# A change to a kernel

A Trainium2 kernel in raw Bass. Each change is traced through the code before it is run; then its result is given, and at the end why.

## The inputs

From the reference program:

~~~python
D_MODEL = 1024
BATCH = 1
SEQ = 512
DEPTH = 1
DEC_BATCH = 8
DEC_SEQ = 8
PAST_LEN = 4096
PAGE_SIZE = 128
HG_HEADS = 8
HG_DK = D_MODEL // HG_HEADS
HG_DV = HG_DK
HG_WIDTH = HG_HEADS * HG_DK
HG_CHUNK = 32
NSA_HEADS = 16
NSA_HD = D_MODEL // NSA_HEADS
NSA_KV_HEADS = 4
NSA_GROUP = NSA_HEADS // NSA_KV_HEADS
NSA_WIDTH = NSA_HEADS * NSA_HD
KV_WIDTH = NSA_KV_HEADS * NSA_HD
N_NSA_BRANCH = 3
CMP_BLOCK = 32
SEL_BLOCK = 64
SEL_TOPK = 8
WINDOW = 512
Q_BLOCK = 128
SEL_Q_BLOCK = 64
FORCE_BONUS = 1.0e4
ATT_SCALE = NSA_HD ** -0.5
N_BRANCH = 2
D_FF = 2816
CONV_W = 3
EPS = 1e-6
NEG = -1e30
IN_SPLITS = (HG_WIDTH,) * 4 + (NSA_WIDTH,) + (KV_WIDTH,) * 6 + (NSA_HEADS * N_NSA_BRANCH, N_BRANCH * D_MODEL)
IN_COLS = sum(IN_SPLITS)
IN_OFFSETS = [int(o) for o in np.cumsum(IN_SPLITS)[:-1]]
kernel_name = 'hybrid_hgrn2_nsa_convffn_step'
_drawn_inputs = setup_inputs
def setup_inputs(seed: int = 0) -> dict:
    key = jax.random.key(seed)
    ks = jax.random.split(key, 24)
    f32 = jnp.float32
    n_pages = PAST_LEN // PAGE_SIZE
    n_used = DEC_BATCH * n_pages
    n_pool = (5 * n_used + 3) // 4
    wb = min(WINDOW, PAST_LEN)
    nrm = lambda k, shape, s: jax.random.normal(k, shape, f32) * s
    page_table = jax.random.permutation(ks[0], n_pool)[:n_used].reshape(DEC_BATCH, n_pages).astype(jnp.int32)
    return {
        'x_prompt': nrm(ks[1], (BATCH, SEQ, D_MODEL), 1.0),
        'x_sample': nrm(ks[2], (DEC_BATCH, DEC_SEQ, D_MODEL), 1.0),
        'cache_cmp_kv': nrm(ks[3], (DEPTH, n_pool, PAGE_SIZE, 2, NSA_KV_HEADS, NSA_HD), 1.0),
        'cache_sel_kv': nrm(ks[4], (DEPTH, n_pool, PAGE_SIZE, 2, NSA_KV_HEADS, NSA_HD), 1.0),
        'page_table': page_table,
        'state_win_kv': nrm(ks[5], (DEPTH, DEC_BATCH, wb, 2, NSA_KV_HEADS, NSA_HD), 1.0),
        'state_hgrn': nrm(ks[6], (DEPTH, DEC_BATCH, HG_HEADS, HG_DK, HG_DV), 0.5),
        'state_conv': nrm(ks[7], (DEPTH, DEC_BATCH, CONV_W - 1, 2 * D_FF), 1.0),
        'w_in': nrm(ks[8], (DEPTH, D_MODEL, IN_COLS), D_MODEL ** -0.5),
        'hg_lb_logits': nrm(ks[9], (DEPTH + 1, HG_WIDTH), 0.1),
        'hg_norm_g': 1.0 + nrm(ks[10], (DEPTH, HG_DV), 0.05),
        'w_out': nrm(ks[11], (DEPTH, D_MODEL, D_MODEL), D_MODEL ** -0.5),
        'w_up': nrm(ks[12], (DEPTH, D_MODEL, 2 * D_FF), D_MODEL ** -0.5),
        'conv_w': nrm(ks[13], (DEPTH, CONV_W, 2 * D_FF), 0.5),
        'conv_b': nrm(ks[14], (DEPTH, 2 * D_FF), 0.01),
        'w_down': nrm(ks[15], (DEPTH, D_FF, D_MODEL), D_FF ** -0.5),
        'g_pre_mix': 1.0 + nrm(ks[16], (DEPTH, D_MODEL), 0.05),
        'g_post_mix': 1.0 + nrm(ks[17], (DEPTH, D_MODEL), 0.05),
        'g_pre_ffn': 1.0 + nrm(ks[18], (DEPTH, D_MODEL), 0.05),
        'g_post_ffn': 1.0 + nrm(ks[19], (DEPTH, D_MODEL), 0.05),
    }
def setup_inputs(seed=0):
    import zlib
    import numpy as np
    out = dict(_drawn_inputs(seed))
    spreads = {}
    factors = {'conv_b': 6.082}
    for name, (base, spread) in spreads.items():
        noise = np.random.default_rng([zlib.crc32(name.encode()), seed]).standard_normal(out[name].shape)
        drawn = base * np.exp(spread * noise) if base else spread * noise
        out[name] = __import__('jax').numpy.asarray(drawn.astype(out[name].dtype))
    for name, factor in factors.items():
        out[name] = (out[name] * factor).astype(out[name].dtype)
    return out
~~~

## The kernel

This version passes the check below. Parts that the changes do not touch are left out, as marked.

~~~python
import numpy as np
import concourse.bass as bass
from concourse import mybir
from contextlib import ExitStack
F32 = mybir.dt.float32
BF16 = mybir.dt.bfloat16
U32 = mybir.dt.uint32
I32 = mybir.dt.int32
ALU = mybir.AluOpType
ACT = mybir.ActivationFunctionType
AX = mybir.AxisListType
P = 128
D = 1024
T = 512
SB = 8
ST = 8
S = SB * ST
N = T + S
NHF = N // 2
KD = D // P
PT = T // P
TT = PT + 1
TR = [P] * PT + [S]
HH = 8
CH = 32
NCH = T // CH
CPT = P // CH
NH, G, R, HD = 16, 4, 4, 64
KV = G * HD
BR = 3
CB = 32
PB = T // CB
NPG = 32
SELB = 64
NSB = NPG * P // SELB
WIN = 512
FF = 2816
NF = FF // P
EPS = 1e-6
NEG = -1.0e30
BONUS = 1.0e4
SCALE = HD ** -0.5
WB = 256
O_HQ, O_HF, O_HI, O_HG, O_NQ, O_KV = 0, D, 2 * D, 3 * D, 4 * D, 5 * D
O_NG = O_KV + 6 * KV
O_MG = O_NG + NH * BR
C_KS, C_VS, C_KW, C_VW = 2 * KV, 3 * KV, 4 * KV, 5 * KV
NSLOT = 4
U_KV = 4 * HH
U_KT = U_KV + 18
U_CM = U_KT + 4
U_NQ = U_CM + 1
U_NG = U_NQ + 8
U_MG = U_NG + 1
U_UP = U_MG + 16
B_KV = 4 * HH
B_NQ = B_KV + 6
B_NG = B_NQ + 4
B_MG = B_NG + 1
B_WO = B_MG + 8
B_UP = B_WO + 4
B_DN = B_UP + NF
DN_T = [(0, 4), (4, 4), (8, 4), (12, 4), (16, 4), (20, 2)]
PGC = 4
NPC = NPG // PGC
NC = NPC + 2
LAG = NC + 6
K_POOL = (0, 1, 2)
KAHEAD, VAHEAD = 4, 3
NKR, NVR = 6, 5
def wait(eng, semaphore, value):
    if value > 0:
        eng.wait_ge(semaphore, value)
def build(nc, x_p, x_s, cache_c, cache_s, ptab, win_kv, st_hg, st_cv, w_in, lb_lg, hg_g, w_out, w_up,
# ... lines 75 to 77 left out
    with ctx:
        def sb(name, shape, dt=F32):
            return ctx.enter_context(nc.sbuf_tensor(name, shape, dt))
        def sem(name):
            return ctx.enter_context(nc.semaphore(name))
# ... lines 83 to 116 left out
        q8f = sb("q8f", [P, 1])
        pidx = sb("pidx", [P, SB, 8], U32)
        gate = sb("gate", [P, TT, NH * BR])
        gateq = sb("gateq", [P, SB, BR])
# ... lines 121 to 127 left out
        M = 48892
        mem = sb("mem", [P, M])
        at = [0]
        def view(n, start=None):
            a = at[0] if start is None else start
            at[0] = a + n
            assert at[0] <= M, (at[0], M)
            return mem[:, a:a + n]
        hT = view(KD * N).rearrange("p (k n) -> p k n", n=N)
        a_ohg = at[0]
        ohg = view(KD * N).rearrange("p (k n) -> p k n", n=N)
        wring = view(NSLOT * KD * WB)
        wslot = [wring[:, s * KD * WB:(s + 1) * KD * WB] for s in range(NSLOT)]
        cmt = view(SB * 2 * KV).rearrange("p (b c) -> p b c", c=2 * KV)
        a_kvt = at[0]
        kvt = view(TT * 6 * KV).rearrange("p (i c) -> p i c", c=6 * KV)
        a_r = at[0]
        CROW = 4 * 2 * KV
        cring = [view(CROW, a_kvt + i * CROW) for i in range(3)]
        cpart = view(2 * KV)
        at[0] = a_r
        qb, gb, eb, rb, fb, xb = [[view(N) for _ in range(2)] for _ in range(6)]
        vt = [view(TT * P).rearrange("p (i c) -> p i c", c=P) for _ in range(2)]
        vm = [view(CPT * P).rearrange("p (c v) -> p c v", v=P) for _ in range(PT)]
        vms = view(SB * P).rearrange("p (b v) -> p b v", v=P)
        att = view(T).rearrange("p (i t) -> p i t", t=P)
        att_s = view(S)
        ktok = view(T).rearrange("p (i t) -> p i t", t=P)
        ktok_s = view(P)
        dec = [view(NCH + SB) for _ in range(2)]
        st = view((NCH + 1) * P).rearrange("p (c v) -> p c v", v=P)
        s0s = [view(SB * P).rearrange("p (b v) -> p b v", v=P) for _ in range(2)]
        s1s = view(SB * P).rearrange("p (b v) -> p b v", v=P)
        at[0] = a_r
        xt = [view(D) for _ in range(2)]
        xn = [view(D) for _ in range(2)]
        junk = view(D)
        crow = view(4 * P).rearrange("p (a c) -> p a c", c=P)
        ptb, ptc = view(SB * NPG).bitcast(I32), view(SB * NPG)
        at[0] = a_r
        onsa = view(KD * N).rearrange("p (k n) -> p k n", n=N)
        kT = view(4 * N).rearrange("p (b g n) -> p b g n", b=2, g=2)
        kcz = view(4 * PB).rearrange("p (g e c) -> p g e c", g=2, e=2)
        qbd = view(SB * 2 * S).rearrange("p (b g q) -> p b g q", b=SB, g=2)
        a_vcz = at[0]
        vcz = view(G * R * HD).rearrange("p (g r d) -> p g r d", g=G, r=R)
        a_d = at[0]
        nqT = view(KD * N).rearrange("p (k n) -> p k n", n=N)
        pr = [view(T) for _ in range(4)]
# ... lines 177 to 179 left out
        pcT = [view(T).rearrange("p (g t) -> p g t", t=P) for _ in range(2)]
        at[0] = a_d
        SELW = NPG * P + S
        SCW = SELW + WIN + S
        sc = [view(SCW), None]
        nr = NSLOT * KD * WB // (PGC * KV)
        ering = [wring[:, s * PGC * KV:(s + 1) * PGC * KV].rearrange("p (g c) -> p g c", c=KV)
                 for s in [(B_MG % NSLOT * (nr // NSLOT) + i) % nr for i in range(nr)]]
        ering += [view(PGC * KV).rearrange("p (g c) -> p g c", c=KV) for _ in range(NKR + NVR - len(ering))]
        kTs = [view(2 * PGC * P).rearrange("p (g n) -> p g n", g=2) for _ in range(2)]
        pTs = [view(PGC * P).rearrange("p (j q) -> p j q", q=P)]
# ... lines 191 to 196 left out
        at[0] = a_vcz
# ... lines 198 to 202 left out
        at[0] = a_x1
# ... lines 204 to 209 left out
        at[0] = a_r + KD * N
        mgb = [view(N) for _ in range(2)]
        junk2 = view(D)
        at[0] = a_f
        gT = view(NF * N).rearrange("p (j n) -> p j n", n=N)
        EXS = 2 + T
        EXT = EXS + SB * (ST + 2)
        ext = [[view(EXT) for _ in range(2)] for _ in range(2)]
        CVW = EXT - 2
# ... lines 219 to 221 left out
        NCO = 2 + 2 * SB
# ... lines 223 to 227 left out
        ps = ctx.enter_context(nc.psum_tensor("ps", [P, 8, 512], F32))
# ... lines 229 to 234 left out
        x_in = [sem("x_in0"), sem("x_in1")]
        rs_ok = sem("rs_ok")
        xn_ok = sem("xn_ok")
        xtr_ok = sem("xtr_ok")
        hT_ok = sem("hT_ok")
        w_in_s = [sem(f"w_in{i}") for i in range(NSLOT)]
        dnb_ok = sem("dnb_ok")
        proj = sem("proj")
        qg_ok = sem("qg_ok")
        cm_ok = sem("cm_ok")
        up_ok = sem("up_ok")
        ssum_ok = sem("ssum_ok")
        a_dn = sem("a_dn")
        v_dn = sem("v_dn")
        idx_ok = sem("idx_ok")
        cg_in = [sem(f"cg_in{i}") for i in range(3)]
        cg_used = sem("cg_used")
        ef_ok = sem("ef_ok")
        lf_ok = sem("lf_ok")
        d_ok = sem("d_ok")
        ex_ok = sem("ex_ok")
        eq_ok = sem("eq_ok")
        kq_ok = sem("kq_ok")
        vt_ok = sem("vt_ok")
        s0_in = [sem("s0_in0"), sem("s0_in1")]
        ktr_ok = sem("ktr_ok")
        ktok_ok = sem("ktok_ok")
        at_ok = sem("at_ok")
        att_ok = sem("att_ok")
        vm_ok = sem("vm_ok")
        u_ok = sem("u_ok")
# ... lines 266 to 342 left out
        gate_d = nc.dram_tensor("gate_scratch", (S, NH * BR), F32, kind="Internal").ap()
        cache_rows = cache_c.rearrange("l n (q r) h g d -> (l n q) (r h g d)", r=4)
# ... lines 345 to 352 left out
        def xrows(i):
            return xp2[i * P:(i + 1) * P, :] if i < PT else xs2
# ... lines 355 to 386 left out
        B_ALL = B_DN + 2 * len(DN_T)
# ... lines 388 to 391 left out
        def pu(u):
            return ps[:, 2 * (u % 2):2 * (u % 2) + 2, 0:NHF]
        def halves(v):
            return v.rearrange("p (a n) -> p a n", a=2)
# ... lines 396 to 415 left out
        UNITS = [(i, h + e, br) for i in range(PT) for h in range(0, NH, 2) for br in range(2) for e in range(2)]
        NU = len(UNITS)
        TLAG, VLAG = 4, 7
        NP = 5
        PIECES = [[(2 * 512 * k, 1024)] for k in range(4)] + [[(NPG * P, S), (SELW, WIN + S)]]
        def lands(ring, pages, window):
            n = []
            for kq in range(SB * (NPC + 1)):
                n.append((n[kq - ring] if kq >= ring else 0) + 16 * (pages if kq % (NPC + 1) < NPC else window))
            return n
        kland, gland = lands(NKR, PGC - len(K_POOL), 1), lands(NKR, len(K_POOL), 0)
        vland = lands(NVR, PGC, 1)
        def v_used(kq):
            bb, cc = divmod(kq - NVR, NPC + 1)
            return NC * bb + cc + 1
        NCST = 30
        WSEQ = [("wo", 0)] + [x for i in range(1, TT) for x in (("wo", i), ("tr", i - 1))] + [("tr", TT - 1)]
        def head(h):
            gp, e, r = h // 8, (h // 4) % 2, h % 4
            return gp, e, gp * 4 + r
        @block.sync
        def _(sp):
# ... lines 438 to 447 left out
            def weights(b):
                if b >= NSLOT:
                    sp.wait_ge(*block_used(b - NSLOT))
                for dst, src in wcols(b):
                    sp.dma_start(dst, src).then_inc(w_in_s[b % NSLOT], 16)
# ... lines 453 to 474 left out
            K_SP = [j for j in range(PGC) if j not in K_POOL]
# ... lines 476 to 518 left out
            sp.wait_ge(kvo_out, 16 * (5 + SB))
            sp.wait_ge(hgo_out, 32 * HH)
            sp.wait_ge(win_out, 16 * SB)
        @block.gpsimd
        def _(pool):
            g = nc.gpsimd
            done = [0]
            def c(ins):
                ins.then_inc(const, 1)
                done[0] += 1
# ... lines 529 to 532 left out
            c(g.iota(q4i[:, :], [[0, 1]], base=0, channel_multiplier=2))
            pool.wait_ge(const, done[0])
            def sel(v, pattern, base, mult, fill, op=ALU.is_ge):
                c(g.affine_select(out=v, in_=v, pattern=pattern, compare_op=op, fill=fill, base=base,
                                  channel_multiplier=mult))
# ... lines 538 to 546 left out
            sel(c16[:, 0, :], [[-1, ST]], 0, 1, NEG)
            sel(c16[:, 1, :], [[1, ST]], -1, -1, NEG)
            pool.wait_ge(const, done[0])
            sel(hmask[:, :].rearrange("p (c t) -> p c t", t=CH), [[-CH, CPT], [0, CH]], 0, 1, 0.0)
            sel(hmask_s[:, :].rearrange("p (c t) -> p c t", t=ST), [[-ST, SB], [0, ST]], 0, 1, 0.0)
            sel(cmask[:, :], [[CH, CPT]], CH - 1, -1, 0.0)
            sel(cmask_s[:, :], [[ST, SB]], ST - 1, -1, 0.0)
            assert done[0] == NCST, done[0]
            pool.wait_ge(idx_ok, 1)
            gathers = [0]
            def gather(n):
                for _ in range(n):
                    k = gathers[0]
                    if k == SB * 8:
                        return
                    wait(pool, cg_used, k - 2)
                    b, q = divmod(k, 8)
                    pool.indirect_dma_start(cring[k % 3], None, cache_rows,
                                            bass.IndirectOffsetOnAxis(pidx[:, b, q:q + 1], 0)).then_inc(cg_in[k % 3], 16)
                    gathers[0] += 1
            gather(3)
            for h in range(HH + 1):
                if h < HH:
                    wait(pool, ohg_ok, h - 1)
                    pool.dma_start(s0s[h % 2], st_hg[0, :, h, :, :].rearrange("b k v -> k b v")).then_inc(s0_in[h % 2], 16)
                if h > 0:
                    o = h - 1
                    vo = vt[o % 2]
                    pool.wait_ge(vt_ok, o + 1)
                    for i in range(PT):
                        if o:
                            pool.wait_ge(u_ok, 6 * (o - 1) + i + 1)
                        g.tensor_tensor(vm[i], vo[:, i, :].unsqueeze(1).to_broadcast([P, CPT, P]),
                                        cmask[:, :].unsqueeze(2).to_broadcast([P, CPT, P]), ALU.mult).then_inc(vm_ok, 1)
                    wait(pool, u_ok, 6 * o)
                    g.tensor_tensor(vms[0:S], vo[0:S, PT, :].unsqueeze(1).to_broadcast([S, SB, P]),
                                    cmask_s[:, :].unsqueeze(2).to_broadcast([S, SB, P]), ALU.mult).then_inc(vm_ok, 1)
                    if h < HH:
                        gather(4)
                    pool.wait_ge(st_ok, 5 * h)
                    pool.dma_start(hgo_p[0, 0, o, :, :], st[:, NCH, :]).then_inc(hgo_out, 16)
                    pool.dma_start(hgo_s[0, :, o, :, :].rearrange("b k v -> k b v"), s1s).then_inc(hgo_out, 16)
                if h < HH:
                    gather(8 - 4 * (h > 0))
            for b in range(SB):
                pool.dma_start(win_s[0, b, 0:WIN - ST].rearrange("w h g d -> w (h g d)"),
                               win_kv[0, b, ST:WIN].rearrange("w h g d -> w (h g d)")).then_inc(win_out, 16)
            def e_gather(kq):
                b, c = divmod(kq, NPC + 1)
                for j in K_POOL:
                    i = b * NPG + c * PGC + j
                    pool.indirect_dma_start(kring[kq % NKR][:, j, :], None, pool_rows,
                                            bass.IndirectOffsetOnAxis(sidx[:, i:i + 1], 0)).then_inc(pg_g[kq % NKR], 16)
            pool.wait_ge(proj, U_NG + 1)
            for kq in range(KAHEAD):
                e_gather(kq)
            for n, (i, h, br) in enumerate(UNITS):
                if n % 2:
                    continue
                pool.wait_ge(cf_ok, n + 1)
                v = pr[n % 4][:, 0:(i + 1) * P]
                g.tensor_scalar(v, v, ssm[:, n % 4:n % 4 + 1], gate[:, i, BR * h + 1 + br:BR * h + 2 + br], ALU.mult, ALU.mult)\
                    .then_inc(pn_ok[0], 1)
            pool.wait_ge(pv_ok, NU)
            pool.wait_ge(qbd_ok, 1)
            for s in range(NC * SB + LAG):
                b, c = divmod(s + KAHEAD, NC)
                if b < SB and c < NPC:
                    kq = b * (NPC + 1) + c
                    if kq >= KAHEAD:
                        wait(pool, ek_ok, kq - NKR + 1)
                        e_gather(kq)
            for j in range(NF):
                pool.wait_ge(ext_ok, j + 1)
                wait(pool, cot_ok, j - 1)
                for a in range(2):
                    e, o = ext[j % 2][a], cog[j % 2][:, a * NCO:(a + 1) * NCO]
# ... lines 624 to 628 left out
        def _(act):
            a = nc.scalar
            n_a = [0]
            def link(ins):
                ins.then_inc(a_dn, 1)
                n_a[0] += 1
                act.wait_ge(a_dn, n_a[0])
# ... lines 636 to 640 left out
            def factor(rows, ss, rs):
                link(a.activation(rs, ss, ACT.Ln, scale=1.0 / D, bias=epsc[0:rows]))
                a.activation(rs, rs, ACT.Exp, scale=-0.5).then_inc(rs_ok, 1)
# ... lines 644 to 649 left out
            def unit(u):
                act.wait_ge(proj, u + 1)
            def h_sig(h, k, buf):
                u = 4 * h + k
                unit(u)
                if k == 0:
                    wait(act, ohg_ok, h - 1)
                a.activation(halves(buf[h % 2]), pu(u), ACT.Sigmoid).then_inc(eq_ok, 1)
            def h_ef(h):
                u = 4 * h + 1
                unit(u)
                a.activation(halves(rb[h % 2]), pu(u), ACT.Sigmoid)
                a.activation(halves(eb[h % 2]), pu(u), ACT.Sigmoid, scale=-1.0).then_inc(ef_ok, 1)
            def h_lf(h):
                act.wait_ge(ef_ok, h + 1)
                a.activation(fb[h % 2], rb[h % 2], ACT.Ln, scale=oml[:, h:h + 1], bias=lb[:, h:h + 1]).then_inc(lf_ok, 1)
            def h_v(h):
                u = 4 * h + 2
                unit(u)
                b0 = 2 * (u % 2)
                a.activation(vt[h % 2][:, 0:PT, :], ps[:, b0, :].rearrange("p (i c) -> p i c", c=P), ACT.Copy)
                a.activation(vt[h % 2][0:S, PT, :], ps[0:S, b0 + 1, 0:P], ACT.Copy).then_inc(vt_ok, 1)
            def h_exps(h):
                act.wait_ge(d_ok, h + 1)
                x, f, r = xb[h % 2], fb[h % 2], rb[h % 2]
                link(a.activation(x, f, ACT.Exp))
                a.activation(f, f, ACT.Exp, scale=-1.0)
                a.activation(r, r, ACT.Exp).then_inc(ex_ok, 1)
            def h_ktok(h):
                act.wait_ge(ktr_ok, h + 1)
                a.activation(ktok, ps[:, 4, :].rearrange("p (i t) -> p i t", t=P), ACT.Copy)
                act.wait_ge(at_ok, h + 1)
                a.activation(ktok_s[0:S, :], ps[0:S, 6, 0:P], ACT.Copy).then_inc(ktok_ok, 1)
            def h_osq(h):
                act.wait_ge(o_ok, h + 1)
                a.activation(fb[h % 2][:, 0:T], ps[:, 7, :], ACT.Square)
                a.activation(fb[h % 2][:, T:N], ps[:, 6, 192:192 + S], ACT.Square).then_inc(osq_ok, 1)
            def h_rs(h):
                act.wait_ge(oss_ok, h + 1)
                act.wait_ge(kq_ok, h + 1)
                q = qb[h % 2]
                link(a.activation(halves(q), ps[:, 4:6, 0:NHF], ACT.Ln, scale=1.0 / P, bias=epsc[:, :]))
                a.activation(q, q, ACT.Exp, scale=-0.5).then_inc(ors_ok, 1)
            def kv_rows(u):
                b, k = divmod(u - U_KV, 3)
                unit(u)
                c0 = b * KV
                if k < 2:
                    ins = a.activation(kvt[:, 2 * k:2 * k + 2, c0:c0 + KV], ps[:, 2 * (u % 2):2 * (u % 2) + 2, 0:KV], ACT.Copy)
                else:
                    ins = a.activation(kvt[0:S, PT, c0:c0 + KV], ps[0:S, 2 * (u % 2), 0:KV], ACT.Copy)
                ins.then_inc(kv_ok, 1)
            for h in range(HH + 1):
                new, old = h < HH, h > 0
                if old:
                    h_sig(h - 1, 3, gb)
                if new:
                    h_sig(h, 0, qb)
                else:
                    act.wait_ge(cg_used, SB * 8)
                    kv_rows(U_KV)
                if old:
                    h_ktok(h - 1)
                if new:
                    h_ef(h)
                    h_lf(h)
                    h_v(h)
                    h_exps(h)
                else:
                    kv_rows(U_KV + 1)
                    kv_rows(U_KV + 2)
                if old:
                    h_osq(h - 1)
                if not new:
                    kv_rows(U_KV + 3)
                if old:
                    h_rs(h - 1)
            for u in range(U_KV + 4, U_KT):
                kv_rows(u)
            act.wait_ge(kv_ok, U_KT - U_KV)
            for k, (op, os) in enumerate(((cmp_p, cmp_s), (sel_p, sel_s), (win_p, None))):
                c0 = 2 * KV * k
                act.dma_start(op[0, 0].rearrange("(i p) h g d -> p i (h g d)", p=P), kvt[:, 0:PT, c0:c0 + 2 * KV]).then_inc(kvo_out, 16)
                if os is not None:
                    act.dma_start(os[0].rearrange("b t h g d -> (b t) (h g d)"), kvt[0:S, PT, c0:c0 + 2 * KV]).then_inc(kvo_out, 16)
            for b in range(SB):
                act.dma_start(win_s[0, b, WIN - ST:WIN].rearrange("w h g d -> w (h g d)"),
                              kvt[b * ST:(b + 1) * ST, PT, C_KW:C_KW + 2 * KV]).then_inc(kvo_out, 16)
            act.wait_ge(ohg_ok, HH)
            act.wait_ge(hgo_out, 32 * HH)
            for u in range(U_KT, U_CM):
                br, gp = divmod(u - U_KT, 2)
# ... lines 742 to 751 left out
            def c_exp(i):
                act.wait_ge(cms_ok, i + 1)
                a.activation(pcw, pcw, ACT.Exp).then_inc(cex_ok, 1)
            def c_evac(i):
                act.wait_ge(cpt_ok, i + 1)
                if i >= 2:
                    act.wait_ge(pv_ok, (i - 1) * NU // PT)
                a.activation(pcT[i % 2], ps[:, 7, :].rearrange("p (g t) -> p g t", t=P), ACT.Copy).then_inc(cpT_ok, 1)
# ... lines 760 to 779 left out
            def e_c2(b):
                act.wait_ge(c1_ok, b + 1)
                a.activation(kcs, cbank[:, 0:2 * P].rearrange("p (g n) -> p g n", g=2), ACT.Copy, scale=1.0 / CB).then_inc(c2_ok, 1)
            def e_c5(b):
                act.wait_ge(c4_ok, b + 1)
                a.activation(psm, cbank[:, 256:384], ACT.Exp, bias=cst2[:, 0:1], accum_out=cst2[:, 1:2]).then_inc(c5_ok, 1)
            def e_c7(b):
                act.wait_ge(c7_ok, b + 1)
                if b >= 2:
                    act.wait_ge(epv_ok, NC * (b - 2) + 1)
                a.activation(pscT[b % 2], cbank[:, 384:512], ACT.Copy).then_inc(c10_ok, 1)
            def e_exp(b, ks):
                for k in ks:
                    if k == 0:
                        act.wait_ge(enm_ok, b + 1)
                    for q, (o, n) in enumerate(PIECES[k]):
                        v = sc[b % 2][:, o:o + n]
                        ins = a.activation(v, v, ACT.Exp, bias=est[:, b % 2, 12 + (q > 0):13 + (q > 0)],
                                           accum_out=est[:, b % 2, 14 + k + (q > 0):15 + k + (q > 0)])
                if 4 in ks:
                    ins.then_inc(eex_ok, 1)
# ... lines 801 to 853 left out
            def f_out(j):
                act.wait_ge(cot_ok, j + 1)
                a.activation(cvo.rearrange("p (a c) -> p a c", a=2)[:, :, j * P:(j + 1) * P],
                             ps[0:NCO, 6 + j % 2, 0:2 * P].rearrange("p (a c) -> p a c", a=2), ACT.Copy).then_inc(cvo_ok, 1)
# ... lines 858 to 891 left out
        def _(dve):
            v = nc.vector
            n_v = [0]
            def mark(ins):
                ins.then_inc(v_dn, 1)
                n_v[0] += 1
            def link(ins):
                mark(ins)
                dve.wait_ge(v_dn, n_v[0])
# ... lines 901 to 930 left out
            dve.wait_ge(actc, 1)
            link(v.tensor_tensor(lbt[:, 0, :], lbt[:, 1, :], lbt[:, 2, :], ALU.add))
            link(v.reciprocal(lbt[:, 0, :], lbt[:, 0, :]))
            link(v.tensor_tensor(lb[:, :], lbt[:, 1, :], lbt[:, 0, :], ALU.mult))
            link(v.tensor_scalar(oml[:, :], lb[:, :], -1.0, 1.0, ALU.mult, ALU.add))
            dve.wait_ge(econst, 2)
            link(v.tensor_copy(pen8[:, :, :], ps[:, 6, 0:2 * ST].rearrange("p (a t) -> p a t", a=2)))
# ... lines 938 to 940 left out
            def norm_tile(i):
                n = TR[i]
                dve.wait_ge(rs_ok, i + 1)
                wait(dve, xtr_ok, i - 1)
                v.tensor_scalar(xn[i % 2][0:n, :], xt[i % 2][0:n, :], st_rs[0:n, 0, i:i + 1], None, ALU.mult).then_inc(xn_ok, 1)
            def tile_out(i, pairn, gcol, count):
                n = TR[i]
                dve.wait_ge(xtr_ok, count)
                src = ps[:, 2 * pairn:2 * pairn + 2, :].rearrange("p a (k n) -> p (a k) n", n=P)[:, :, 0:n]
                v.tensor_tensor(hT[:, :, i * P:i * P + n], src, par[:, gcol:gcol + 8].unsqueeze(2).to_broadcast([P, KD, n]),
                                ALU.mult).then_inc(hT_ok, 1)
            norm_tile(0)
            for i in range(TT):
                if i + 1 < TT:
                    norm_tile(i + 1)
                tile_out(i, i % 2, 0, i + 1)
            mark(v.memset(att, 0.0))
            mark(v.memset(att_s, 0.0))
            sums = [0]
            def rowsum(n):
                for _ in range(n):
                    k = sums[0]
                    if k == SB * 8:
                        return
                    b, q = divmod(k, 8)
                    dve.wait_ge(cg_in[k % 3], 16 * (k // 3 + 1))
                    out = cmt[:, b, :] if q == 0 else cpart
                    ins = v.tensor_reduce(out, cring[k % 3].rearrange("p (r c) -> p c r", r=4), AX.X, ALU.add)
                    ins.then_inc(cg_used, 1)
                    dve.wait_ge(cg_used, k + 1)
                    if q:
                        link(v.tensor_tensor(cmt[:, b, :], cmt[:, b, :], cpart, ALU.add))
                    sums[0] += 1
            def prep2(h):
                r, f = rb[h % 2], fb[h % 2]
                dve.wait_ge(lf_ok, h + 1)
                link(v.tensor_tensor_scan(r, scanm[:, :], f, 0.0, ALU.mult, ALU.add))
                for (o, m, c, t) in ((0, T, NCH, CH), (T, S, SB, ST)):
                    rv = r[:, o:o + m].rearrange("p (c t) -> p c t", t=t)
                    ins = v.tensor_tensor(f[:, o:o + m].rearrange("p (c t) -> p c t", t=t), rv,
                                          rv[:, :, t - 1:t].to_broadcast([P, c, t]), ALU.subtract)
                ins.then_inc(d_ok, 1)
            def silu(h, k, buf, count):
                u = 4 * h + k
                b = buf[h % 2]
                dve.wait_ge(eq_ok, count)
                v.tensor_tensor(halves(b), pu(u), halves(b), ALU.mult).then_inc(qg_ok, 1)
            def kq(h):
                q, e, r, f, x = qb[h % 2], eb[h % 2], rb[h % 2], fb[h % 2], xb[h % 2]
                dve.wait_ge(ex_ok, h + 1)
                dve.wait_ge(qg_ok, 2 * h + 1)
                for (o, m, t, k, n) in ((0, T, CH, 0, NCH), (T, S, ST, NCH, SB)):
                    mark(v.tensor_copy(dec[h % 2][:, k:k + n], r[:, o:o + m].rearrange("p (c t) -> p c t", t=t)[:, :, t - 1]))
                dve.wait_ge(v_dn, n_v[0])
                v.scalar_tensor_tensor(e, e, oml[:, h:h + 1], f, ALU.mult, ALU.mult)
                v.tensor_tensor(x, x, q, ALU.mult)
                v.tensor_tensor(r, r, q, ALU.mult).then_inc(kq_ok, 1)
            def masked(h):
                dve.wait_ge(at_ok, h + 1)
                v.copy_predicated(att, hmask[:, :].bitcast(U32).unsqueeze(1).to_broadcast([P, PT, P]),
                                  ps[:, 5, :].rearrange("p (i t) -> p i t", t=P))
                dve.wait_ge(ktok_ok, h + 1)
                v.copy_predicated(att_s[0:S, :], hmask_s[:, :].bitcast(U32), ps[0:S, 6, 128:128 + S]).then_inc(att_ok, 1)
            def states(h):
                d = dec[h % 2]
                wait(dve, hgo_out, 32 * h)
                for i in range(PT):
                    dve.wait_ge(u_ok, 6 * h + i + 1)
                    for c in range(CPT):
                        k = i * CPT + c
                        up = ps[:, 4 + i % 2, c * P:(c + 1) * P]
                        if k == 0:
                            ins = v.tensor_copy(st[:, 1, :], up)
                        else:
                            ins = v.scalar_tensor_tensor(st[:, k + 1, :], st[:, k, :], d[:, k:k + 1], up, ALU.mult, ALU.add)
                        if c < CPT - 1:
                            link(ins)
                    ins.then_inc(st_ok, 1)
                    dve.wait_ge(st_ok, 5 * h + i + 1)
                dve.wait_ge(s0_in[h % 2], 16 * (h // 2 + 1))
                for b in range(SB):
                    if b % 4 == 0:
                        dve.wait_ge(u_ok, 6 * h + 5 + b // 4)
                    ins = v.scalar_tensor_tensor(s1s[:, b, :], s0s[h % 2][:, b, :], d[:, NCH + b:NCH + b + 1],
                                                 ps[:, 4 + b // 4, (b % 4) * P:(b % 4 + 1) * P], ALU.mult, ALU.add)
                ins.then_inc(st_ok, 1)
            def head_out(h):
                q = qb[h % 2]
                dve.wait_ge(ors_ok, h + 1)
                dve.wait_ge(qg_ok, 2 * h + 2)
                v.scalar_tensor_tensor(q[:, 0:T], ps[:, 7, :], par[:, 32:33], q[:, 0:T], ALU.mult, ALU.mult)
                link(v.scalar_tensor_tensor(q[:, T:N], ps[:, 6, 192:192 + S], par[:, 32:33], q[:, T:N], ALU.mult, ALU.mult))
                v.tensor_tensor(ohg[:, h, :], q, gb[h % 2], ALU.mult).then_inc(ohg_ok, 1)
            for h in range(HH + 1):
                new, old = h < HH, h > 0
                if old:
                    silu(h - 1, 3, gb, 2 * h)
                if new:
                    silu(h, 0, qb, 2 * h + 1)
                if old:
                    masked(h - 1)
                if new:
                    rowsum(2)
                if old:
                    states(h - 1)
                if new:
                    prep2(h)
                    rowsum(3)
                    kq(h)
                    rowsum(3)
                if old:
                    head_out(h - 1)
            dve.wait_ge(ohg_ok, HH)
            dve.wait_ge(hgo_out, 32 * HH)
            mark(v.memset(kcz, 0.0))
            link(v.memset(vcz, 0.0))
            dve.wait_ge(proj, U_CM + 1)
            b0 = 2 * (U_CM % 2)
            for e in range(2):
                v.tensor_copy(kcz[64 * e:64 * e + 64, :, e, :], ps[64 * e:64 * e + 64, b0, 0:2 * PB].rearrange("p (g c) -> p g c", g=2))
            for r in range(R):
                ins = v.tensor_copy(vcz[CB * r:CB * r + CB, :, r, :], ps[CB * r:CB * r + CB, b0 + 1, 0:KV].rearrange("p (g d) -> p g d", g=G))
            ins.then_inc(cm_ok, 1)
            link(v.memset(qbd, 0.0))
            dve.wait_ge(nq_ok, 8)
            for gp in range(2):
                for e in range(2):
                    for r in range(R):
# ... lines 1069 to 1074 left out
            def c_scores(i):
                wait(dve, cpr_ok, i)
                dve.wait_ge(csc_ok, i + 1)
                for gp in range(2):
                    mark(v.tensor_tensor(pcw[:, 8 * gp:8 * gp + 8, :].rearrange("p (e r) c -> p e r c", e=2),
                                         ps[:, 7, gp * P:(gp + 1) * P].rearrange("p (r e c) -> p e r c", r=R, e=2),
                                         cpen[:, i:i + 1, :].unsqueeze(1).to_broadcast([P, 2, R, PB]), ALU.add))
                dve.wait_ge(v_dn, n_v[0])
                link(v.tensor_reduce(cst1[:, 0, :], pcw, AX.X, ALU.max))
                v.tensor_tensor(pcw, pcw, cst1[:, 0, :].unsqueeze(2).to_broadcast([P, NH, PB]), ALU.subtract).then_inc(cms_ok, 1)
            def c_probs(i):
                dve.wait_ge(cex_ok, i + 1)
                link(v.tensor_tensor(pcw, pcw, cm01[:, i:i + 1, :].to_broadcast([P, NH, PB]), ALU.mult))
                link(v.tensor_reduce(cst1[:, 1, :], pcw, AX.X, ALU.add))
                link(v.tensor_scalar(cst1[:, 1, :], cst1[:, 1, :], 1e-30, None, ALU.max))
                link(v.reciprocal(cst1[:, 1, :], cst1[:, 1, :]))
                link(v.tensor_tensor(cst1[:, 2, :], cst1[:, 1, :], gv[:, i, :, 0], ALU.mult))
                wait(dve, cpt_ok, i)
                v.tensor_tensor(pcm[:, :, 0:PB], pcw, cst1[:, 2, :].unsqueeze(2).to_broadcast([P, NH, PB]), ALU.mult).then_inc(cpr_ok, 1)
            def pair_out(k):
                i, hp = divmod(k, NH // 2)
                dve.wait_ge(pv_ok, 4 * (k + 1))
                v.tensor_copy(onsa[:, hp, i * P:(i + 1) * P], ps[:, 5 + k % 2, 0:P]).then_inc(on_ok, 1)
# ... lines 1098 to 1100 left out
            for n in range(NU + VLAG + 1):
                if n < NU:
                    i, h, br = UNITS[n]
                    dve.wait_ge(sc_ok, n + 1)
                    wait(dve, p_ok, n - 3)
                    v.tensor_reduce(nmx[:, n % 4:n % 4 + 1], ps[:, n % 3, 0:(i + 1) * P], AX.X, ALU.max, negate=True).then_inc(nm_ok, 1)
                m = n - 2
                if 0 <= m < NU:
# ... lines 1109 to 1123 left out
            def e_c4(b):
                dve.wait_ge(c3_ok, b + 1)
                v.tensor_reduce(cst2[:, 0:1], cbank[:, 256:384], AX.X, ALU.max, negate=True).then_inc(c4_ok, 1)
            def e_c6(b):
                dve.wait_ge(c5_ok, b + 1)
                link(v.reciprocal(cst2[:, 2:3], cst2[:, 1:2]))
                link(v.tensor_scalar(psm, psm, cst2[:, 2:3], None, ALU.mult))
                wait(dve, c7_ok, b)
                v.tensor_scalar(psg, psm, gateq[:, b, 0:1], 1.0 / CB, ALU.mult, ALU.mult)
                pv2 = psm.rearrange("p (s c) -> p s c", c=2)
                v.tensor_tensor(pair, pv2[:, :, 0], pv2[:, :, 1], ALU.add).then_inc(c6_ok, 1)
            def e_c8(b):
                q = G * ST
                dve.wait_ge(c7_ok, b + 1)
                dve.wait_ge(c10_ok, b + 1)
                wait(dve, c9_ok, b)
                v.memset(imp[0:q, NSB:NSB + 1], BONUS)
                v.tensor_copy(imp[0:q, 1:NSB], cbank[0:q, 1:NSB])
                link(v.tensor_scalar(imp[0:q, 0:1], cbank[0:q, 0:1], BONUS, None, ALU.add))
                link(v.max(out=est[0:q, 0, 24:32], in_=imp[0:q, :]))
                link(v.match_replace(out=imr[0:q, :], in_to_replace=est[0:q, 0, 24:32], in_values=imp[0:q, :], imm_value=-1.0))
                link(v.tensor_tensor(pen32[0:q, :], imr[0:q, :], imp[0:q, :], ALU.is_equal))
                v.tensor_scalar(pen32[0:q, :], pen32[0:q, :], NEG, None, ALU.mult).then_inc(c8_ok, 1)
            def e_c10(b):
                dve.wait_ge(c9_ok, b + 1)
                v.tensor_copy(penq[b % 2], cbank[:, 64:64 + NSB + 1]).then_inc(pq_ok, 1)
                dve.wait_ge(pq_ok, b + 1)
            def e_scale(b, pieces):
                for k in pieces:
                    for q, (a, n) in enumerate(PIECES[k]):
                        x = sc[b % 2][:, a:a + n]
                        ins = v.tensor_scalar(x, x, est[:, b % 2, 20 + (q > 0):21 + (q > 0)], None, ALU.mult)
                    ins.then_inc(epn_ok, 1)
            def e_out(b):
                dve.wait_ge(epv_ok, NC * (b + 1))
                for g in range(G):
                    q = R * ST
                    ins = v.tensor_copy(osb[q * g:q * g + q, b, :], obank[q * g:q * g + q, HD * (g % 2):HD * (g % 2) + HD])
                ins.then_inc(eo_ok, 1)
# ... lines 1163 to 1169 left out
            for s in range(NC * SB + LAG + 1):
# ... lines 1171 to 1175 left out
                if b < SB:
# ... lines 1177 to 1182 left out
                    if c < NPC:
                        link(v.tensor_tensor(w[:, c * 512:(c + 1) * 512].rearrange("p (s k) -> p s k", k=SELB),
                                             bank.rearrange("p (s k) -> p s k", k=SELB),
                                             penq[b % 2][:, 8 * c:8 * c + 8].unsqueeze(2).to_broadcast([P, 8, SELB]), ALU.add))
                        v.tensor_reduce(x[:, c:c + 1], w[:, c * 512:(c + 1) * 512], AX.X, ALU.max).then_inc(esc_ok, 1)
                    elif c == NPC:
                        v.tensor_tensor(w[:, SELW:SELW + ST], bank[:, 0:ST], pen8[:, 1, :], ALU.add)
                        link(v.tensor_copy(w[:, SELW + ST:SELW + WIN], bank[:, ST:WIN]))
                        v.tensor_reduce(x[:, 10:11], w[:, SELW:SELW + WIN], AX.X, ALU.max).then_inc(esc_ok, 1)
                    else:
                        mark(v.tensor_tensor(w[:, NPG * P:SELW], bank[:, 0:S], pnew[:, b, :], ALU.add))
                        link(v.tensor_tensor(w[:, SELW + WIN:SCW], bank[:, S:2 * S], pnew[:, b, :], ALU.add))
                        mark(v.tensor_reduce(x[:, 8:9], w[:, NPG * P:SELW], AX.X, ALU.max))
                        v.tensor_reduce(x[:, 11:12], w[:, SELW + WIN:SCW], AX.X, ALU.max).then_inc(esc_ok, 1)
                        dve.wait_ge(esc_ok, s + 1)
                        v.tensor_reduce(x[:, 12:13], x[:, 0:9], AX.X, ALU.max, negate=True)
                        v.tensor_reduce(x[:, 13:14], x[:, 10:12], AX.X, ALU.max, negate=True).then_inc(enm_ok, 1)
                if c == 4 and 0 < b <= SB:
                    y = est[:, (b - 1) % 2, :]
# ... lines 1202 to 1222 left out
            for u in range(U_MG, U_UP):
# ... lines 1224 to 1229 left out
                else:
# ... lines 1231 to 1233 left out
                    link(v.tensor_tensor(m, onsa[:, j, :], m, ALU.mult))
                    v.tensor_tensor(ohg[:, j, :], ohg[:, j, :], m, ALU.add).then_inc(u_hT, 1)
            dve.wait_ge(par_in, 16 * 8)
            for i in range(TT + 1):
                if i < TT:
# ... lines 1239 to 1244 left out
                    link(v.scalar_tensor_tensor(hv.rearrange("p (a c) -> p a c", a=2), ps[0:n, 2 * w:2 * w + 2, :],
                                                st_rs[0:n, 1, i:i + 1], gqm[0:n].rearrange("p (a c) -> p a c", a=2), ALU.mult, ALU.mult))
                    v.tensor_tensor(x1[0:n, i, :], hv, xr[i % 2][0:n], ALU.add).then_inc(x1_ok, 1)
                if i >= 1:
                    tile_out(i - 1, WSEQ.index(("tr", i - 1)) % 4, 8, TT + i)
                if i < TT:
                    dve.wait_ge(rs_ok, TT + 2 * i + 2)
                    v.tensor_scalar(hv, x1[0:n, i, :], st_rs[0:n, 2, i:i + 1], None, ALU.mult).then_inc(xn_ok, 1)
            for j in range(NF):
                dve.wait_ge(ext_ok, j + 1)
# ... lines 1255 to 1275 left out
            def half_sums(i):
                n = TR[i]
                dve.wait_ge(fo_ok, TT + i + 1)
                v.tensor_tensor(st_ss[0:n, 3, i:i + 1], st_ss[0:n, 3, i:i + 1], st_ss[0:n, 0, i:i + 1], ALU.add).then_inc(ssum_ok, 1)
            half_sums(0)
            for i in range(TT):
# ... lines 1282 to 1295 left out
        def _(pe):
            t = nc.tensor
            def weights(b):
                pe.wait_ge(w_in_s[b % NSLOT], landed[b])
# ... lines 1300 to 1325 left out
            def feature(u, lhs):
                banks_free(u)
                for a in range(2):
                    for k in range(KD):
                        mm = t.matmul(ps[:, 2 * (u % 2) + a, 0:NHF], lhs(k), hT[:, k, a * NHF:(a + 1) * NHF],
                                      start=(k == 0), stop=(k == KD - 1))
                mm.then_inc(proj, 1)
            def rows(u, k3, b):
                banks_free(u)
                w = wslot[b % NSLOT].rearrange("p (k c) -> p k c", c=WB)
                for a, i in enumerate(range(2 * k3, min(2 * k3 + 2, TT))):
                    n = TR[i]
                    for k in range(KD):
                        mm = t.matmul(ps[0:n, 2 * (u % 2) + a, 0:WB], hT[:, k, i * P:i * P + n], w[:, k, :],
                                      start=(k == 0), stop=(k == KD - 1))
                mm.then_inc(proj, 1)
            def wcol(b, m):
                w = wslot[b % NSLOT].rearrange("p (k c) -> p k c", c=WB)
                return lambda k: w[:, k, m * P:(m + 1) * P]
# ... lines 1345 to 1367 left out
            def transposes(i, pairn, src):
                n = TR[i]
                for k in range(KD):
                    mm = t.transpose(ps[:, 2 * pairn + k // 4, (k % 4) * P:(k % 4) * P + n], src[0:n, k * P:(k + 1) * P],
                                     ident[0:n, 0:n])
                mm.then_inc(xtr_ok, 1)
# ... lines 1374 to 1390 left out
            def h_updates(h, tiles):
                if tiles[0] == 0:
                    pe.wait_ge(ktok_ok, h + 1)
                    pe.wait_ge(att_ok, h + 1)
                for i in tiles:
                    pe.wait_ge(vm_ok, 5 * h + i + 1)
                    if i >= 2:
                        pe.wait_ge(st_ok, 5 * h + i - 1)
                    t.matmul(ps[:, 4 + i % 2, :], ktok[:, i, :], vm[i].rearrange("p c v -> p (c v)"), start=True, stop=True)\
                        .then_inc(u_ok, 1)
            def h_updates_s(h):
                pe.wait_ge(vm_ok, 5 * h + 5)
                for a in range(2):
                    pe.wait_ge(st_ok, 5 * h + 3 + a)
                    t.matmul(ps[:, 4 + a, :], ktok_s[0:S, :], vms[0:S, 4 * a:4 * a + 4, :].rearrange("p b v -> p (b v)"),
                             start=True, stop=True).then_inc(u_ok, 1)
# ... lines 1407 to 1425 left out
            def h_sums(h):
                pe.wait_ge(osq_ok, h + 1)
                pe.wait_ge(st_ok, 5 * h + 5)
                for a in range(2):
                    mm = t.matmul(ps[:, 4 + a, 0:NHF], ones[:, :], fb[h % 2][:, a * NHF:(a + 1) * NHF], start=True, stop=True)
                mm.then_inc(oss_ok, 1)
            def kv_unit(u):
                b, k = divmod(u - U_KV, 3)
                if k == 0:
                    weights(B_KV + b)
                rows(u, k, B_KV + b)
            pe.wait_ge(hT_ok, TT)
            def h_first(h):
                h_updates(h, (0, 1))
            def h_rest(h):
                if h == HH - 1:
                    h_updates(h, (2, 3))
                h_updates_s(h)
                h_out(h)
            STAGES = (h_keys, h_first, h_rest, h_sums)
# ... lines 1446 to 1489 left out
            def c_scores(i):
                if i:
                    pe.wait_ge(cpT_ok, i)
                for j in range(8):
                    gp = j // R
                    mm = t.matmul(ps[:, 7, j * 2 * PB:(j + 1) * 2 * PB], nqT[:, j, i * P:(i + 1) * P],
                                  kcz[:, gp, :, :].rearrange("p e c -> p (e c)"), start=True, stop=True)
                mm.then_inc(csc_ok, 1)
            def c_transposes(i):
                pe.wait_ge(cpr_ok, i + 1)
                for g in range(G):
                    mm = t.transpose(ps[:, 7, g * P:(g + 1) * P], pcm[:, g * R:(g + 1) * R, :].rearrange("p r c -> p (r c)"), ident[:, :])
                mm.then_inc(cpt_ok, 1)
# ... lines 1503 to 1552 left out
            def e_c1(b):
                wait(pe, pq_ok, b)
                for gp in range(2):
                    mm = t.transpose(cbank[:, gp * P:(gp + 1) * P], cmt[:, b, gp * P:(gp + 1) * P], ident[:, :])
                mm.then_inc(c1_ok, 1)
            def e_c3(b):
                pe.wait_ge(c2_ok, b + 1)
                for gp in range(2):
                    mm = t.matmul(cbank[64 * gp:64 * gp + 64, 256:384], qbd[:, b, gp, :], kcs[:, gp, :], start=True, stop=True)
                mm.then_inc(c3_ok, 1)
            def e_c7(b):
                pe.wait_ge(c6_ok, b + 1)
                t.transpose(cbank[:, 384:512], psg, ident[:, :])
                t.matmul(cbank[0:G * ST, 0:NSB], rmat[:, :], pair, start=True, stop=True).then_inc(c7_ok, 1)
            def e_c9(b):
                pe.wait_ge(c8_ok, b + 1)
                t.matmul(cbank[:, 64:64 + NSB + 1], rmatT[:, :], pen32[0:G * ST, :], start=True, stop=True).then_inc(c9_ok, 1)
# ... lines 1570 to 1661 left out
            for idx, (what, i) in enumerate(WSEQ):
                w = idx % 4
                if idx >= 4:
                    ww, j = WSEQ[idx - 4]
                    pe.wait_ge(x1_ok if ww == "wo" else hT_ok, j + 1 if ww == "wo" else TT + j + 1)
                n = TR[i]
                if what == "tr":
# ... lines 1669 to 1680 left out
            def cin(j):
                wait(pe, ext_ok, j - 1)
                for x in range(2):
                    mm = t.transpose(ps[:, 4 + j % 2, x * 2 * SB:(x + 1) * 2 * SB], cvi[:, x * FF + j * P:x * FF + (j + 1) * P],
                                     ident[0:2 * SB, 0:2 * SB])
                mm.then_inc(cin_ok, 1)
            def cot(j):
                pe.wait_ge(cog_ok, j + 1)
                wait(pe, cvo_ok, j - 1)
                for x in range(2):
                    mm = t.transpose(ps[0:NCO, 6 + j % 2, x * P:(x + 1) * P], cog[j % 2][:, x * NCO:(x + 1) * NCO], ident[:, :])
                mm.then_inc(cot_ok, 1)
# ... lines 1693 to 1733 left out
_INS = ['x_prompt', 'x_sample', 'cache_cmp_kv', 'cache_sel_kv', 'page_table', 'state_win_kv', 'state_hgrn', 'state_conv',
        'w_in', 'hg_lb_logits', 'hg_norm_g', 'w_out', 'w_up', 'conv_w', 'conv_b', 'w_down',
        'g_pre_mix', 'g_post_mix', 'g_pre_ffn', 'g_post_ffn']
_OUTS = [(1, T, D), (SB, ST, D), (1, 1, T, 2, G, HD), (1, SB, ST, 2, G, HD), (1, 1, T, 2, G, HD), (1, SB, ST, 2, G, HD),
         (1, 1, WIN, 2, G, HD), (1, SB, WIN, 2, G, HD), (1, 1, HH, P, P), (1, SB, HH, P, P), (1, 1, 2, 2 * FF), (1, SB, 2, 2 * FF)]
def kernel(**inputs):
# ... lines 1740 to 1743 left out
    for name in _INS:
        a = np.ascontiguousarray(inputs[name])
        arrays[f"in_{name}"] = a
        args.append(nc.dram_tensor(f"in_{name}", a.shape, mybir.dt.from_np(a.dtype), kind="ExternalInput").ap())
    for i, shape in enumerate(_OUTS):
        args.append(nc.dram_tensor(f"out_{i}", shape, F32, kind="ExternalOutput").ap())
# ... lines 1750 to 1753 left out
~~~

## The check

Each version is built for the chip and then run in the instruction-level simulator with its race detector on. The run must end, and the outputs must be finite and agree with the reference within bounds. A version can fail by a data race, a semaphore race, a deadlock, NaN or inf, wrong values, a read of memory that it has not written, or a refusal by the build. The simulator fills memory that was never written with NaN and refuses most reads of bytes that still belong to an earlier tile.

## Change 1, to the kernel above

~~~diff
--- before.py
+++ after.py
@@ -143,9 +143,9 @@
         kvt = view(TT * 6 * KV).rearrange("p (i c) -> p i c", c=6 * KV)
         a_r = at[0]
         CROW = 4 * 2 * KV
-        cring = [view(CROW, a_kvt + i * CROW) for i in range(3)]
-        cpart = view(2 * KV)
-        at[0] = a_r
+        cacc = [view(CROW, a_kvt + i * CROW) for i in range(4)]
+        a_h = at[0]
+        assert a_h >= a_r
         qb, gb, eb, rb, fb, xb = [[view(N) for _ in range(2)] for _ in range(6)]
         vt = [view(TT * P).rearrange("p (i c) -> p i c", c=P) for _ in range(2)]
         vm = [view(CPT * P).rearrange("p (c v) -> p c v", v=P) for _ in range(PT)]
@@ -158,7 +158,7 @@
         st = view((NCH + 1) * P).rearrange("p (c v) -> p c v", v=P)
         s0s = [view(SB * P).rearrange("p (b v) -> p b v", v=P) for _ in range(2)]
         s1s = view(SB * P).rearrange("p (b v) -> p b v", v=P)
-        at[0] = a_r
+        at[0] = a_h
         xt = [view(D) for _ in range(2)]
         xn = [view(D) for _ in range(2)]
         junk = view(D)
@@ -247,7 +247,7 @@
         a_dn = sem("a_dn")
         v_dn = sem("v_dn")
         idx_ok = sem("idx_ok")
-        cg_in = [sem(f"cg_in{i}") for i in range(3)]
+        ca_in = [sem(f"ca_in{i}") for i in range(4)]
         cg_used = sem("cg_used")
         ef_ok = sem("ef_ok")
         lf_ok = sem("lf_ok")
@@ -559,12 +559,19 @@
                     k = gathers[0]
                     if k == SB * 8:
                         return
-                    wait(pool, cg_used, k - 2)
-                    b, q = divmod(k, 8)
-                    pool.indirect_dma_start(cring[k % 3], None, cache_rows,
-                                            bass.IndirectOffsetOnAxis(pidx[:, b, q:q + 1], 0)).then_inc(cg_in[k % 3], 16)
+                    half, q, a = k // 32, k // 4 % 8, k % 4
+                    b = 4 * half + a
+                    if q == 0:
+                        wait(pool, cg_used, b - 3)
+                        pool.indirect_dma_start(cacc[a], None, cache_rows,
+                                                bass.IndirectOffsetOnAxis(pidx[:, b, q:q + 1], 0)).then_inc(ca_in[a], 16)
+                    else:
+                        pool.wait_ge(ca_in[a], 16 * (8 * half + q))
+                        pool.indirect_dma_start(cacc[a], None, cache_rows,
+                                                bass.IndirectOffsetOnAxis(pidx[:, b, q:q + 1], 0),
+                                                compute_op=ALU.add).then_inc(ca_in[a], 16)
                     gathers[0] += 1
-            gather(3)
+            gather(4)
             for h in range(HH + 1):
                 if h < HH:
                     wait(pool, ohg_ok, h - 1)
@@ -706,7 +713,7 @@
                 if new:
                     h_sig(h, 0, qb)
                 else:
-                    act.wait_ge(cg_used, SB * 8)
+                    act.wait_ge(cg_used, SB)
                     kv_rows(U_KV)
                 if old:
                     h_ktok(h - 1)
@@ -959,17 +966,11 @@
             sums = [0]
             def rowsum(n):
                 for _ in range(n):
-                    k = sums[0]
-                    if k == SB * 8:
-                        return
-                    b, q = divmod(k, 8)
-                    dve.wait_ge(cg_in[k % 3], 16 * (k // 3 + 1))
-                    out = cmt[:, b, :] if q == 0 else cpart
-                    ins = v.tensor_reduce(out, cring[k % 3].rearrange("p (r c) -> p c r", r=4), AX.X, ALU.add)
-                    ins.then_inc(cg_used, 1)
-                    dve.wait_ge(cg_used, k + 1)
-                    if q:
-                        link(v.tensor_tensor(cmt[:, b, :], cmt[:, b, :], cpart, ALU.add))
+                    b = sums[0]
+                    acc = cacc[b % 4]
+                    dve.wait_ge(ca_in[b % 4], 16 * 8 * (b // 4 + 1))
+                    link(v.tensor_tensor(acc[:, 0:4 * KV], acc[:, 0:4 * KV], acc[:, 4 * KV:8 * KV], ALU.add))
+                    v.tensor_tensor(cmt[:, b, :], acc[:, 0:2 * KV], acc[:, 2 * KV:4 * KV], ALU.add).then_inc(cg_used, 1)
                     sums[0] += 1
             def prep2(h):
                 r, f = rb[h % 2], fb[h % 2]
@@ -1039,17 +1040,15 @@
                     silu(h, 0, qb, 2 * h + 1)
                 if old:
                     masked(h - 1)
-                if new:
-                    rowsum(2)
                 if old:
                     states(h - 1)
                 if new:
                     prep2(h)
-                    rowsum(3)
                     kq(h)
-                    rowsum(3)
                 if old:
                     head_out(h - 1)
+                if h == HH // 2 or h == HH:
+                    rowsum(4)
             dve.wait_ge(ohg_ok, HH)
             dve.wait_ge(hgo_out, 32 * HH)
             mark(v.memset(kcz, 0.0))
~~~

### Trace

1. The hunks, in diff order.
 - Views: `cring` (3 slots) and `cpart` go. `cacc` comes in with 4 slots of `CROW` from `a_kvt`. `a_h = at[0]` becomes the base of the head-phase views.
 - The `xt`/`xn`/`junk` group also moves to `a_h`.
 - Semaphores: `cg_in[3]` becomes `ca_in[4]`.
 - `gather`: index k is now split into half, q, a. q = 0 is a plain indirect DMA; q > 0 accumulates with `compute_op=ALU.add`. The prologue becomes `gather(4)`.
 - ACT: the wait before `kv_rows(U_KV)` becomes `cg_used >= SB`, which is 8.
 - `rowsum`: each trip handles one batch row with two tensor adds and one `cg_used` increment.
 - DVE head loop: the `rowsum(2)`, `rowsum(3)`, `rowsum(3)` calls go. `rowsum(4)` runs at the end of trips h = 4 and h = 8.

2. Space, in fp32 columns. hT and ohg take 2 x 4608 = 9216, wring 8192 (17408), and cmt 4096, so `a_kvt` = 21504. kvt takes 5 x 1536 = 7680, so `a_r` = 29184. Four slots of 2048 end at 29696 = `a_h`, so `assert a_h >= a_r` holds. The head views then add 6912 + 1280 + 2048 + 1024 + 512 + 64 + 512 + 128 + 48 + 2176 + 2048 + 1024 = 17776, ending at 47472. M is 48892, so 1420 columns (5680 bytes) remain. The build has room.

3. Does the tail of `cacc[3]`, columns 29184 to 29695, meet another live tile? The head views and the `xt` group both start at 29696, so neither touches it, and their offsets relative to each other are unchanged. `onsa` begins at 29184, but `pair_out` writes it on DVE after the head loop and after every `rowsum`. The kvt rows, written by ACT, overlap the slots and are held behind `act.wait_ge(cg_used, SB)`. The printed accesses are kept apart.

4. Gather data and operands. For k = 0..3: half 0, q 0, a 0..3, so b = 0..3, plain writes that initialise whole slots. k = 4 is q 1, a 0, and waits `ca_in[0] >= 16`. k = 31 is q 7, a 3, and waits `ca_in[3] >= 112`. Each slot has one DMA in flight, and the next waits for the full count. That is the ordering the Trainium skill's page on DMA requires for an accumulate that reads its destination and writes it later. The same page ties accumulation to the GpSimd queue, which is the queue used, with no cast (all F32). Each semaphore belongs to one slot, so another slot's partial increments cannot meet its wait.

5. Arithmetic of `rowsum`. The accumulated slot holds 4 row groups of 512. The first add folds columns 0..1023 with 1024..2047 and is linked. The second folds 0..511 with 512..1023 into `cmt[:, b, :]`. The total is the same 32-row sum. The DVE wait is 128 for b < 4 and 256 for b >= 4, which equals eight DMAs of 16 per half. Values would agree if the code is reached.

6. Pool's trip counts. `gather(4)` issues k = 0..3. In trip h = 0, `gather(8)` issues k = 4..11. Each of trips 1 to 6 issues four in the `if h < HH: gather(4)` line and four in `gather(8 - 4 * (h > 0))`.
 - h = 1: k = 12..19.
 - h = 2: k = 20..27.
 - h = 3: k = 28..31 in the middle, then k = 32..35 at the end.
At k = 32: half 1, q 0, a 0, b = 4, so `wait(pool, cg_used, b - 3)` waits for `cg_used >= 1`. That wait stands in the Pool program at the end of trip 3, ahead of everything in trip 4.

7. When does `cg_used` first become 1? Its only printed increment is in `rowsum`, on DVE. The first call is now at the end of DVE trip h = 4, after `states(3)` and `head_out(3)`. Can DVE reach that point while Pool is stopped at k = 32?

8. DVE trip 4 runs `states(3)`, whose first wait is `dve.wait_ge(u_ok, 6 * h + i + 1)` = 19. Each head gives 6 `u_ok` increments: four from `h_updates`, two from `h_updates_s`. Value 19 is therefore the first update of head 3. PE issues it after `pe.wait_ge(vm_ok, 5 * h + i + 1)` = 16.

9. Who supplies `vm_ok` = 16? Pool gives five per head, under `o = h - 1`. Heads 0, 1 and 2 are served in trips 1, 2 and 3, giving 15. Head 3's first `g.tensor_tensor(vm[i], ...)` is in Pool trip 4, behind the k = 32 wait. The cycle is Pool (`cg_used >= 1`) -> DVE (`u_ok >= 19`) -> PE (`vm_ok >= 16`) -> Pool. No alternative increment of any of the three appears in the printed lines. `h_keys`, `h_out` and the stage interleaving on PE are left out, but the printed `h_updates` wait alone sets this link.

10. Could the earlier Pool trips drain differently? Pool's trip 3 middle needs `st_ok >= 15`, from `states(2)` in DVE trip 3, which in turn needs head 2's `vm` from Pool trip 3, already issued by then. So the run proceeds up to k = 32, and DVE goes as far as `states(3)`. Before the change, `cg_used` rose by eight in each DVE trip from h = 0, so Pool's wait was fed continuously. Removing those calls removed the supply.

11. A second place: ACT trip h = 8. After `h_sig(7, 3, gb)` ACT waits `cg_used >= 8` before `h_ktok(7)`. DVE trip 8 runs `masked(7)`, which waits `ktok_ok >= 8`, before its closing `rowsum(4)`. With only the h = 4 call finished, `cg_used` is at most 4. ACT waits for DVE and DVE for ACT, a separate cycle that would stop the run even if the Pool one were absent.

12. Weighing. Space, operand legality, slot ordering and the sums all close. Two wait cycles remain. The one met first is Pool at k = 32 holding back head 3's `vm`, certain on every schedule because each edge is an in-order wait on its engine. The ACT cycle at h = 8 comes later. The forecast is a deadlock part-way through the head loop, before any output comparison.

Verdict before the run: it deadlocks (chance of passing: 2 in 100).

### Result

The version deadlocked.

~~~text
DeadlockException: Deadlock detected!
simulate(): machine quiescent with 25 timeline(s) still parked — deadlock:
  core 0 I-10654: parked on SemWait { wait: SyncWait { sync_type: semaphore, id: 143, ant_name: Some("vm_ok"), wait_mode: sem_ge_imm, wait_value: Some(16), wait_reg: None }, receive_overhead_ns: 29 }
  core 0 I-108: parked on SemWait { wait: SyncWait { sync_type: semaphore, id: 117, ant_name: Some("proj"), wait_mode: sem_ge_imm, wait_value: Some(19), wait_reg: None }, receive_overhead_ns: 0 }
  core 0 I-3571: parked on SemWait { wait: SyncWait { sync_type: semaphore, id: 129, ant_name: Some("cg_used"), wait_mode: sem_ge_imm, wait_value: Some(1), wait_reg: None }, receive_overhead_ns: 8 }
  core 0 I-4837: parked on SemWait { wait: SyncWait { sync_type: semaphore, id: 117, ant_name: Some("proj"), wait_mode: sem_ge_imm, wait_value: Some(19), wait_reg: None }, receive_overhead_ns: 8 }
[cut]
~~~

## Trying a fix

Step 9 found this cycle: the cut message shows its `vm_ok` 16 and `cg_used` 1 waits; `proj` 19 is held up behind them. The `rowsum(4)` condition is at fault. Each call must come one trip earlier, which also cures step 11's ACT cycle.

~~~diff
--- before.py
+++ after.py
@@ -1048,5 +1048,5 @@
                 if old:
                     head_out(h - 1)
-                if h == HH // 2 or h == HH:
+                if h == HH // 2 - 1 or h == HH - 1:
                     rowsum(4)
             dve.wait_ge(ohg_ok, HH)
~~~

Pool issues k = 28..31 and 60..63 in the middle of trips 3 and 7, after the `vm` that `states` needs, so each call can finish. The first supplies k = 32..35 their `cg_used` 1 to 4, the second supplies ACT its 8. Space and counts are unchanged. The risk is behind the old stop: values of the accumulating gathers, or a left-out reader of `cmt`. Both look sound, so a pass is likely. Chance of passing: 88 in 100.

The patched version passed the check.

The run confirms the order, space, slots and sums together; it tested neither call alone, and the patched version was not run on a chip. The patch cures the fault and keeps the change. "Each call must come one trip earlier" is too strong: ahead of `states(3)` or `masked(7)` suffices.

## Why change 1 failed

An engine runs nothing behind a semaphore wait that is not met, so a consumer that frees a slot may not itself stand behind work that the producer issues after its wait. The rule comes from the code and the message. Before the change, `rowsum` consumed eight gathers in each of trips 0 to 7, which kept Pool fed. A chip would hang as well: the Trainium skill's page on debugging hangs lists unsatisfiable semaphore waits as a cause.

The trace in hindsight. Steps 6 to 9 decided it. One detail of step 8 is false: the first wait of `states(3)` is `wait(dve, hgo_out, 32 * h)`, which asks for 96, and the `u_ok` wait follows it. Pool issues the six DMAs that give 96 before it reaches k = 32, so that wait can be met and the verdict stands. Step 8's four `h_updates` per head rests partly on left-out lines for tiles 2 and 3 of earlier heads. Step 11's second cycle is real by the code but was not run, since the first stopped the machine; the patched version lacks it, because its second `rowsum(4)` ends trip 7, before `masked(7)`. The passing run agrees with steps 2 to 5 on space, slot ordering and sums.

To carry over. When a change moves the consumer that frees ring slots to a later place, take each producer wait that needs a freed slot, and check that neither the consumer's call nor anything ahead of it on its engine waits, directly or through another engine, on work the producer issues after that wait.
